# A change to a kernel

A Trainium2 kernel in raw Bass. Each change is traced through the code before it is run; then its result is given, and at the end why.

## The inputs

From the reference program:

~~~python
D_MODEL = 1024
BATCH = 1
SEQ = 256
DEPTH = 2
PLE_DIM = 256
CHUNK = 128
EPS = 1e-6
N_BRANCH = 2
M_HEADS = 4
M_QK = 128
M_V = 256
M_INNER = M_HEADS * M_V
S_INNER = 2 * D_MODEL
S_HEADDIM = 64
S_HEADS = S_INNER // S_HEADDIM
S_GROUPS = 4
S_STATE = 128
S_CONV = 4
S_CONV_DIM = S_INNER + 2 * S_GROUPS * S_STATE
D_FF = 2816
SPLIT_SIZES = (M_HEADS * M_QK, M_HEADS * M_QK, M_INNER, M_INNER, M_HEADS, M_HEADS,
               S_INNER, S_CONV_DIM, S_HEADS, N_BRANCH * D_MODEL)
D_IN = 2 * M_HEADS * M_QK + 2 * M_INNER + 2 * M_HEADS + S_INNER + S_CONV_DIM + S_HEADS + N_BRANCH * D_MODEL
kernel_name = "hybrid_mlstm_ssd_macaron_trunk"
~~~

The reference program's inputs, by name, type and shape:

~~~text
x: float32 [1, 256, 1024]
p: float32 [2, 1, 256, 256]
g_ffn1: float32 [2, 1024]
w1_ffn1: float32 [2, 1024, 2816]
w3_ffn1: float32 [2, 1024, 2816]
w2_ffn1: float32 [2, 2816, 1024]
g_mix: float32 [2, 1024]
w_in: float32 [2, 1024, 10280]
b_igate: float32 [2, 4]
b_fgate: float32 [2, 4]
g_mlstm_head: float32 [2, 4, 256]
conv_w: float32 [2, 4, 3072]
conv_b: float32 [2, 3072]
dt_bias: float32 [2, 32]
a_log: float32 [2, 32]
d_skip: float32 [2, 32]
g_ssm_out: float32 [2, 2048]
w_branch_a: float32 [2, 1024, 1024]
w_branch_b: float32 [2, 2048, 1024]
w_out: float32 [2, 1024, 1024]
g_ffn2: float32 [2, 1024]
w1_ffn2: float32 [2, 1024, 2816]
w3_ffn2: float32 [2, 1024, 2816]
w2_ffn2: float32 [2, 2816, 1024]
g_ple: float32 [2, 1024]
w_ple_gate: float32 [2, 1024, 1024]
w_ple: float32 [2, 256, 1024]
g_final: float32 [1024]
~~~

## The kernel

This version passes the check below. Parts that the changes do not touch are left out, as marked.

~~~python
from contextlib import ExitStack
import concourse.bass as bass
from concourse import mybir
F32 = mybir.dt.float32
F32R = mybir.dt.float32r
BF16 = mybir.dt.bfloat16
ALU = mybir.AluOpType
ACT = mybir.ActivationFunctionType
AX_X = mybir.AxisListType.X
P = 128
EPS = 1e-6
RING = 3
def trunk(nc, T, out):
    DEPTH, D, FF = T["w1_ffn1"].shape
    S = T["x"].shape[1]
    CH = 128
    NC = S // CH
    D_IN = T["w_in"].shape[2]
    MH = T["b_igate"].shape[1]
    MV = T["g_mlstm_head"].shape[2]
    MQK = 128
    SH = T["dt_bias"].shape[1]
    SI = T["g_ssm_out"].shape[1]
    HP = SI // SH
    SCONV, CDIM = T["conv_w"].shape[1:]
    NG = 4
    EH = SH // NG
    PLE = T["p"].shape[3]
    KD = D // P
    NP = 2 * P
    FT = FF // NP
    assert NC == 2 and MH == NG and MV == 2 * P and EH * HP == 4 * P and PLE == 2 * P and S == NP
    assert D_IN == 2 * MH * MQK + 2 * MH * MV + 2 * MH + SI + CDIM + SH + 2 * D
    C_Q, C_K = 0, MH * MQK
    C_V = 2 * MH * MQK
    C_O = C_V + MH * MV
    C_IF = C_O + MH * MV
    C_Z = C_IF + 2 * MH
    C_X = C_Z + SI
    C_B = C_X + SI
    C_C = C_B + NG * P
    C_DT = C_X + CDIM
    C_G = C_DT + SH
    U_FFN = 3 * FT
    GU = 9
    BC, QK, X01, X23, V, Z0, Z1, O, GA = range(GU)
    K_MIX = U_FFN
    K_GB = K_MIX + NG * GU
    K_MERGE = K_GB + 4
    K_OUT = K_MERGE + 12
    K_FFN2 = K_OUT + 4
    K_PLE = K_FFN2 + U_FFN
    NU = K_PLE + 4
    NE = NG * GU + 4
    assert NU % RING == 0 and GU % RING == 0 and U_FFN % RING == 0 and FT % 2 == 1
    ctx = ExitStack()
    with ctx:
        top = [nc.sbuf_base + 64 if isinstance(nc.sbuf_base, int) else 1024]
        top[0] = (top[0] + 63) // 64 * 64
        def at(name, shape, dt, off):
            n = 1
            for d in shape[1:]:
                n *= d
            n *= 2 if dt == BF16 else 4
            return nc.alloc_sbuf_tensor_at(name, shape, dt, offset=off), off + (n + 31) // 32 * 32
        def sb(name, shape, dt=F32):
            t, top[0] = at(name, shape, dt, top[0])
            return t
# ... lines 69 to 78 left out
        U_HI, U_LO = (u_hi, u_hi, ha_hi, ha_hi), (u_lo, u_lo, ha_lo, ha_lo)
# ... lines 80 to 111 left out
        gcw = sb("gcw", [P, SCONV, 6])
        gcb = sb("gcb", [P, 6])
# ... lines 114 to 132 left out
        xcv, a = at("xcv", [P, 4, S], F32, a)
        bcv, a = at("bcv", [P, 2, S], F32, a)
        R, _ = at("R", [P, 2, 2, 2, P], F32R, a)
        cs, a = at("cs", [P, EH, P], F32, a)
# ... lines 137 to 148 left out
        st, a = at("st", [P, EH * HP], F32, a)
        xin, a = at("xin", [P, 2, 2, S + 3], F32, a)
        zth, a = at("zth", [P, 2, S], F32, a)
        vtok, a = at("vtok", [P, NC, 258], F32, a)
# ... lines 153 to 182 left out
        r_f, a5 = at("r_f", [MH, S], F32, a5)
        r_b, a5 = at("r_b", [MH, S], F32, a5)
        r_w, a5 = at("r_w", [MH, S], F32, a5)
        r_m, a5 = at("r_m", [MH, S], F32, a5)
        r_x, a5 = at("r_x", [MH, 6, P], F32, a5)
        assert a5 <= late_end
        top_all = max(a, a2, a3, a4, a5)
        assert top_all <= nc.sbuf_usable_end
        bank = [ctx.enter_context(nc.psum_tensor(f"bank{i}", [P, 512], F32)) for i in range(8)]
        def two(b):
            return bank[b][:, :].rearrange("p (m s) -> p m s", m=2)
        def half(q):
            return slice(q * (D // 2), (q + 1) * (D // 2))
        def chunk(c):
            return slice(c * P, (c + 1) * P)
        def four(x):
            return x[:, :, :].rearrange("p a b -> p (a b)").rearrange("p (k m) -> p k m", k=4)
        def rows(x):
            return x[:, :, :].rearrange("p a b -> p (a b)").rearrange("p (k m) -> p k m", k=2)
        names = """up0_done h1T_done res_done uT_done gate_done y_out_ready rB_ready z_tanh o_tanh gate_tanh evac par_ready rdiag_ready rB_done ydiag_ready yB_done yB_ready wsm_hi_ready wsm_ready pre_row_ready pre_ready acs_exp cs_ready y_done ysum_ready
            gtk_ready w_raw0 w_raw1 w_raw2 w_hi w_lo unit_done const_ready in_loaded par_loaded
            wsm_loaded p_loaded out_stored rows_done par_tr h_ready sq_ready var_ready rms_ready
             u_hi_ready u_lo_ready silu_done prod_done h1_hi_ready h1_ready small_done x_abs sp_exp
            dA_ready ea_ready cum_done cum_exp row_tr row_ready row_back tok_ready r_built seg_done exp_done
            conv_done tanh_done cv_ready scores_done d_ready p_exp pm_ready sct_ready cb_done cbm_done
            btok_ready m_ready xtr_done xw_ready heads_done cst_ready num0_ready yi_done im_done st_ready
            inter_ready num1_ready nsq_ready hvar_ready hrms_ready hn_ready hnT_done y_ready zth_ready
            ha32_ready ha_hi_ready ha_ready group_ready group_free ysq_ready yb_hi_ready yb_ready yss_done
            yvar_ready yrms_ready merge_read mrg_ready m_hi_ready m_lo_ready ple_tanh pt_done pt_ready pp_done
            pp_ready g_fin_loaded row_bcast dve_chain pool_chain""".split()
        sem = {n: ctx.enter_context(nc.semaphore(n)) for n in names}
        w_raw = [sem["w_raw0"], sem["w_raw1"], sem["w_raw2"]]
        block = ctx.enter_context(nc.Block())
        class Chain:
            def __init__(self, eng, s):
                self.eng, self.s, self.n = eng, s, 0
            def add(self, ins):
                ins.then_inc(self.s, 1)
                self.n += 1
            def wait(self):
                if self.n:
                    self.eng.wait_ge(self.s, self.n)
            def clear(self):
                if self.n:
                    self.eng.wait_ge(self.s, self.n)
                    self.eng.sem_clear(self.s)
                self.n = 0
        @block.sync
        def _(sp):
            def load(k, slot, src, dst, lay):
                sp.wait_ge(sem["w_lo"], lay * NU + k + 1)
                n = src.shape[1] // 2
                sp.dma_start(dst[:, 0:n], src[:, 0:n]).then_inc(w_raw[slot], 16)
                sp.dma_start(dst[:, n:], src[:, n:]).then_inc(w_raw[slot], 16)
            def cols(w, lay, c0, slot):
                src = w[lay].rearrange("(k p) m -> p k m", p=P)[:, :, c0:c0 + NP]
                return src, raw[slot][:, :, :]
            def dcols(w, lay, c0, slot):
                src = w[lay].rearrange("(k p) m -> p k m", p=P)[:, :, bass.ds(c0, NP)]
                return src, raw[slot][:, :, :]
            def wide(k, w, lay, rows0, c0):
                slot = k % RING
                sp.wait_ge(sem["w_lo"], lay * NU + k + 1)
                src = w[lay].rearrange("(k p) m -> p k m", p=P)[:, rows0:rows0 + 4, c0:c0 + 512]
                dst = four(raw[slot])
                sp.dma_start(dst[:, 0:2], src[:, 0:2]).then_inc(w_raw[slot], 16)
                sp.dma_start(dst[:, 2:4], src[:, 2:4]).then_inc(w_raw[slot], 16)
            def pair(k, slot, w1, w3, lay, rows0, c0):
                sp.wait_ge(sem["w_lo"], lay * NU + k + 1)
                dst = four(raw[slot])
                for i, w in enumerate((w1, w3)):
                    src = w[lay].rearrange("(k p) m -> p k m", p=P)[:, rows0:rows0 + 4, bass.ds(c0, NP)]
                    sp.dma_start(dst[:, :, i * NP:(i + 1) * NP], src).then_inc(w_raw[slot], 16)
            def tall(k, slot, w, lay, j):
                src = w[lay, bass.ds(j * NP, NP), :].rearrange("(k p) m -> p k m", p=P)
                load(k, slot, src, rows(raw[slot]), lay)
            def ffn(k0, w1, w3, w2, lay):
                for r in range(2):
                    pair(k0 + r, (k0 + r) % RING, w1, w3, lay, 4 * r, 0)
                for j in range(FT - 1):
                    a, b, c = [(k0 + 2 + r) % RING for r in range(3)]
                    pair(k0 + 2 + j * 3, a, w1, w3, lay, 0, (j + 1) * NP)
                    pair(k0 + 3 + j * 3, b, w1, w3, lay, 4, (j + 1) * NP)
                    tall(k0 + 4 + j * 3, c, w2, lay, j)
                tall(k0 + U_FFN - 1, (k0 + U_FFN - 1) % RING, w2, lay, FT - 1)
            W = T["w_in"]
# ... lines 269 to 273 left out
                    def two_cols(p, ca):
                        s = (K_MIX + p) % RING
                        wv = W[lay].rearrange("(k p) m -> p k m", p=P)
                        sp.wait_ge(sem["w_lo"], lay * NU + g * GU + (K_MIX + p + 1))
                        sp.dma_start(raw[s][:, :, 0:P], wv[:, :, bass.ds(ca, P)]).then_inc(w_raw[s], 16)
                        sp.dma_start(raw[s][:, :, P:NP], wv[:, :, bass.ds(ca + NG * P, P)]).then_inc(w_raw[s], 16)
                    def one(p, c):
                        s = (K_MIX + p) % RING
                        load(K_MIX + g * GU + p, s, *dcols(W, lay, c, s), lay)
# ... lines 283 to 314 left out
        def _(pool):
# ... lines 316 to 331 left out
            ch.clear()
            def power(n, ready, src, done, dst):
                pool.wait_ge(sem[ready], n)
                g_.tensor_tensor(dst, src, m_half[:, :].broadcast_to([P, dst.shape[1]]), ALU.pow).then_inc(sem[done], 1)
            def row_norm(n):
                power(n + 1, "var_ready", var[:, :], "rms_ready", rms[:, :])
            for lay in range(DEPTH):
                row_norm(lay * 4)
                row_norm(lay * 4 + 1)
                with nc.gpsimd.Fori(0, NG) as g:
                    G = pool.snap(lay * NG + g)
# ... lines 343 to 349 left out
                    g_.tensor_copy(gdk[:, :], dcol[:, bass.ds(g * 4, 4)])
                    g_.tensor_copy(ghn[:, :], par[:, bass.ds(g * 2 + 136, 2)]).then_inc(sem["group_ready"], 1)
                    for c in range(NC):
                        for b in range(4):
# ... lines 354 to 362 left out
                        if c == 0:
                            pool.wait_ge(sem["tok_ready"], lay * 2 + 2)
                            g_.tensor_copy(gtk[:, :].unsqueeze(2), tokc[:, :, bass.ds(g, 1)]).then_inc(sem["gtk_ready"], 1)
                    pool.wait_ge(sem["p_exp"], G + 1)
                    g_.tensor_tensor(pm[:, :, :], pm[:, :, :], tri_le[:, :].unsqueeze(1).broadcast_to([P, NC, P]),
                                     ALU.mult).then_inc(sem["pm_ready"], 1)
                    pool.wait_ge(sem["cbm_done"], G + 1)
                    for c in range(NC):
                        pool.wait_ge(sem["exp_done"], G * 4 + (2 * c + 2))
# ... lines 372 to 388 left out
        def _(act):
# ... lines 390 to 403 left out
            def hi(lay, k, k3, slot):
                act.wait_ge(w_raw[slot], (lay * (NU // RING) + k3 + 1) * 32)
                act.wait_ge(sem["unit_done"], lay * NU + k + 1)
                a_.activation(whi[slot][:, :, :], raw[slot][:, :, :], ACT.Copy).then_inc(sem["w_hi"], 1)
            def shi(lay, k):
                lay, k = lay + k // NU, k % NU
                if lay < DEPTH:
                    hi(lay, k, k // RING, k % RING)
            def features(lay, n, c, order):
                N = lay * 4 + n
                for q in range(2):
                    act.wait_ge(sem["uT_done"], N * 4 + 2 * c + q + 1)
                    for k in range(4 * q, 4 * q + 4):
                        a_.activation(U_HI[n][:, k, chunk(c)], bank[order[2 * c + q]][:, chunk(k % 4)], ACT.Copy,
                                      scale=par[:, 144 + 8 * n + k:145 + 8 * n + k]).then_inc(sem["u_hi_ready"], 1)
            def mean_square(lay, n, c):
                N = lay * 4 + n
                for q in range(2):
                    act.wait_ge(sem["h_ready"], N * 4 + (4 if c else 2 if n % 4 else 3))
                    if N + c:
                        act.wait_ge(sem["sq_ready"], N * 4 + 2 * c + q - 1)
                    a_.activation(squares[:, q, :], h[:, c, half(q)], ACT.Square, scale=(2 if n == 3 else 1) * D ** -0.5,
                                  accum_out=msq[:, q, c:c + 1]).then_inc(sem["sq_ready"], 1)
            def norm(lay, n, order, weights):
                features(lay, n, 0, order)
                if n == 1:
                    features(lay, n, 1, order)
                    weights()
                    mean_square(lay, n, 0)
                else:
                    weights()
                    mean_square(lay, n, 0)
                    features(lay, n, 1, order)
                mean_square(lay, n, 1)
            def row_scale(lay, n):
                act.wait_ge(sem["rB_done"], lay + 1)
                a_.activation(rB[:, :], bank[6][:, S:2 * S], ACT.Copy).then_inc(sem["rB_ready"], 1)
            def ffn(lay, f, k0):
                F = lay * 2 + f
                def silu(done_sem, done_value, c, b):
                    act.wait_ge(sem[done_sem], done_value)
                    a_.activation(sa[:, c, :], bank[6 - 2 * b + c][:, 0:NP], ACT.Silu,
                                  scale=rms[:, c:c + 1]).then_inc(sem["silu_done"], 1)
                def h1_high(n, b):
                    act.wait_ge(sem["h1T_done"], n)
                    a_.activation(h1_hi[b][:, :, :], two(6 - 2 * b), ACT.Copy).then_inc(sem["h1_hi_ready"], 1)
# ... lines 450 to 456 left out
                    def sh(r):
                        k = k0 + 4 + 3 * b + r
                        hi(lay, k + jj * 6, k // RING + jj * 2, k % RING)
                    sh(0)
                    h1_high(F * FT + j + 1, b)
                    sh(1)
                    silu("up0_done", F * FT + j + 2, 0, 1 - b)
                    silu("unit_done", lay * NU + jj * 6 + (3 * b + k0 + 3 + RING + 1), 1, 1 - b)
                    if last:
                        h1_high(F * FT + FT, 0)
                    sh(2)
                with nc.scalar.Fori(0, (FT - 3) // 2) as jj:
                    block(jj, 0)
                    block(jj, 1)
                block((FT - 3) // 2, 0)
                block((FT - 3) // 2, 1, last=True)
                norm(lay, 2 * f + 1, (4, 5, 6, 7), lambda: shi(lay, k0 + U_FFN + 1))
            def groups(lay):
                def body(g, first):
                    G = act.snap(lay * NG + g)
                    def step(p):
                        k = K_MIX + p + 2
                        hi(lay, g * GU + k, g * (GU // RING) + k // RING, k % RING)
                    def scaled(p):
                        act.wait_ge(sem["evac"], lay * NE + g * GU + (p + RING + 1))
                    def tanh_conv(i, dst):
                        act.wait_ge(sem["conv_done"], G * 3 + (i + 1))
                        a_.activation(cth[:, :, :], dst, ACT.Tanh).then_inc(sem["tanh_done"], 1)
                    def decay(c):
                        for b in range(2):
                            act.wait_ge(sem["seg_done"], G * 8 + (4 * c + 2 * b + 4))
                            a_.activation(seg[:, c, 4 * b:4 * b + 4, :],
                                          bank[4 + 2 * c + b][:, :].rearrange("p (e t) -> p e t", e=4),
                                          ACT.Exp).then_inc(sem["exp_done"], 1)
                    def decay_from_start():
                        for b in range(2):
                            act.wait_ge(sem["seg_done"], G * 8 + 10)
                            a_.activation(cs[:, 4 * b:4 * b + 4, :], bank[4 + b][:, :].rearrange("p (e t) -> p e t", e=4),
                                          ACT.Exp).then_inc(sem["acs_exp"], 1)
                    def score_exp():
                        act.wait_ge(sem["d_ready"], G + 1)
                        a_.activation(pm[:, :, :], pm[:, :, :], ACT.Exp, scale=-1.0).then_inc(sem["p_exp"], 1)
                    step(0)
                    step(1)
                    if first:
                        row_scale(lay, 1)
                    tanh_conv(0, bcv[:, :, :])
                    if first:
                        act.wait_ge(sem["x_abs"], lay + 1)
                        a_.activation(sp_b[:, :, :], sp_a[:, :, :], ACT.Exp, scale=-1.0).then_inc(sem["sp_exp"], 1)
                        act.wait_ge(sem["row_bcast"], 1)
                        a_.activation(e_a[:, :], row_all[:, lay, 40:72], ACT.Exp).then_inc(sem["ea_ready"], 1)
                    step(2)
                    if not first:
                        decay(0)
                    step(3)
                    if first:
                        act.wait_ge(sem["cum_done"], lay + 1)
                        a_.activation(w_end[:, :], bank[7][:, 0:SH], ACT.Exp).then_inc(sem["cum_exp"], 1)
                        decay(0)
                        act.wait_ge(sem["row_back"], lay + 1)
                        tk = bank[6][:, 0:24].rearrange("p (a h) -> p a h", a=6)
                        a_.activation(tokc[:, 0:2, :], tk[:, 0:2, :], ACT.Copy).then_inc(sem["tok_ready"], 1)
                        a_.activation(tokc[:, 2:6, :], tk[:, 2:6, :], ACT.Exp).then_inc(sem["tok_ready"], 1)
                        tanh_conv(1, xcv[:, 0:2, :])
                    else:
                        tanh_conv(1, xcv[:, 0:2, :])
                        score_exp()
                        decay(1)
                        decay_from_start()
                    step(4)
                    if first:
                        score_exp()
                    tanh_conv(2, xcv[:, 2:4, :])
                    if first:
                        decay(1)
                        decay_from_start()
                    act.wait_ge(sem["gtk_ready"], G + 1)
                    act.wait_ge(sem["cbm_done"], G + 1)
                    a_.activation(ktok[:, :], bank[5][:, 384:512], ACT.Copy, scale=gtk[:, 5:6])
                    a_.activation(btok[:, :], bank[5][:, 256:384], ACT.Copy).then_inc(sem["btok_ready"], 1)
                    step(5)
                    scaled(Z0)
                    a_.activation(zth[:, :, :], zs[:, 0:2, :], ACT.Tanh, scale=0.5).then_inc(sem["z_tanh"], 1)
                    step(6)
                    act.wait_ge(sem["heads_done"], G + 1)
                    a_.activation(cst[:, 0:257], bank[3][:, 0:257], ACT.Copy).then_inc(sem["cst_ready"], 1)
                    a_.activation(num[:, 0, 0:257], bank[4][:, 0:257], ACT.Copy).then_inc(sem["num0_ready"], 1)
                    step(7)
                    scaled(Z1)
                    act.wait_ge(sem["zth_ready"], G * 2 + 1)
                    a_.activation(zth[:, :, :], zs[:, 2:4, :], ACT.Tanh, scale=0.5).then_inc(sem["z_tanh"], 1)
                    act.wait_ge(sem["im_done"], G + 1)
                    a_.activation(inter[:, 0:257], bank[3][:, 0:257], ACT.Copy, scale=gtk[:, 4:5]).then_inc(sem["inter_ready"], 1)
                    act.wait_ge(sem["yi_done"], G + 1)
                    a_.activation(st[:, :], bank[4][:, :], ACT.Copy).then_inc(sem["st_ready"], 1)
                    act.wait_ge(sem["num1_ready"], G + 1)
                    for c in range(NC):
                        squares = (pm, scT)[c][:, :, :].rearrange("p a b -> p (a b)")
                        i = a_.activation(squares, num[:, c, 0:MV], ACT.Square, accum_out=nss[:, c:c + 1])
                    i.then_inc(sem["nsq_ready"], 1)
                    step(8)
                    scaled(O)
                    a_.activation(osg[:, :, :], osg[:, :, :], ACT.Tanh, scale=0.5).then_inc(sem["o_tanh"], 1)
                    act.wait_ge(sem["ha32_ready"], G + 1)
                    a_.activation(ha_hi[:, bass.ds(g * 2, 2), :], osg[:, :, :], ACT.Copy).then_inc(sem["ha_hi_ready"], 1)
                    act.wait_ge(sem["y_ready"], G + 1)
                    a_.activation(zs[:, :, :], y_feat[:, bass.ds(g * 4, 4), :], ACT.Square).then_inc(sem["ysq_ready"], 1)
                    scaled(GA)
                    a_.activation(gate_a[:, bass.ds(g * 2, 2), :], gate_a[:, bass.ds(g * 2, 2), :], ACT.Tanh,
                                  scale=0.5).then_inc(sem["gate_tanh"], 1)
                body(0, True)
                with nc.scalar.Fori(1, NG) as g:
                    body(g, False)
            for lay in range(DEPTH):
# ... lines 572 to 585 left out
                for q in range(4):
                    shi(lay, K_GB + q + 2)
                    for t in range(4 * q, 4 * q + 4):
                        i = a_.activation(yb_hi[:, t, :], y_feat[:, t, :], ACT.Copy, scale=par[:, 120 + t:121 + t])
                    i.then_inc(sem["yb_hi_ready"], 1)
                    act.wait_ge(sem["evac"], lay * NE + (NG * GU + q + RING + 1))
                    a_.activation(gate_b[:, 2 * q:2 * q + 2, :], gate_b[:, 2 * q:2 * q + 2, :], ACT.Tanh, scale=0.5)\
                        .then_inc(sem["gate_tanh"], 1)
                act.wait_ge(sem["yB_done"], lay + 1)
# ... lines 595 to 615 left out
                def gate(done_sem, done_value, c, q):
                    act.wait_ge(sem[done_sem], done_value)
                    a_.activation(gate_t[c][:, :], bank[2 * c + q][:, :], ACT.Tanh, scale=rms[:, c:c + 1])\
                        .then_inc(sem["ple_tanh"], 1)
# ... lines 620 to 640 left out
        def _(dve):
# ... lines 642 to 651 left out
            def lo(lay, k, slot):
                dve.wait_ge(sem["w_hi"], lay * NU + k + 1)
                v_.tensor_tensor(wlo[slot][:, :, :], raw[slot][:, :, :], whi[slot][:, :, :].bitcast(F32),
                                 ALU.subtract).then_inc(sem["w_lo"], 1)
            def slo(lay, k):
                lay, k = lay + k // NU, k % NU
                if lay < DEPTH:
                    lo(lay, k, k % RING)
            def done(lay, k):
                dve.wait_ge(sem["unit_done"], lay * NU + k + (RING + 1))
            def scale_column(sums, scale, ready):
                for c in range(NC):
                    ch.add(v_.scalar_tensor_tensor(out=mdiag[:, c, :], in0=sums[:, c * P:(c + 1) * P], scalar=scale,
                                                   in1=ident[:, :], op0=ALU.mult, op1=ALU.mult,
                                                   accum_out=var[:, c:c + 1]))
                ch.wait()
                v_.tensor_scalar(var[:, :], var[:, :], EPS, None, ALU.add).then_inc(sem[ready], 1)
            def scale_diagonal(ready):
                for c in range(NC):
                    i = v_.tensor_scalar(rdiag[:, c, :], ident[:, :], rms[:, c:c + 1], None, ALU.mult)
                i.then_inc(sem[ready], 1)
            def variance(lay, n):
                N = lay * 4 + n
                dve.wait_ge(sem["sq_ready"], N * 4 + 4)
                v_.scalar_tensor_tensor(out=var[:, :], in0=msq[:, 0, :], scalar=(4 if n == 3 else 1) * EPS, in1=msq[:, 1, :],
                                        op0=ALU.add, op1=ALU.add).then_inc(sem["var_ready"], 1)
            def low(lay, n, c, order):
                N = lay * 4 + n
                for k in range(KD):
                    dve.wait_ge(sem["u_hi_ready"], N * 16 + c * KD + k // 4 * 4 + 4)
                    v_.scalar_tensor_tensor(out=U_LO[n][:, k, chunk(c)], in0=bank[order[2 * c + k // 4]][:, chunk(k % 4)],
                                            scalar=par[:, 144 + 8 * n + k:145 + 8 * n + k],
                                            in1=U_HI[n][:, k, chunk(c)].bitcast(F32), op0=ALU.mult, op1=ALU.subtract)\
                        .then_inc(sem["u_lo_ready"], 1)
            def residual(c, q):
                v_.scalar_tensor_tensor(out=h[:, c, half(q)], in0=bank[2 * c + q][:, :], scalar=0.5, in1=h[:, c, half(q)],
                                        op0=ALU.mult, op1=ALU.add).then_inc(sem["h_ready"], 1)
# ... lines 689 to 701 left out
            def row_scale(lay, n):
                variance(lay, n)
                dve.wait_ge(sem["rms_ready"], lay * 4 + n + 1)
                scale_diagonal("rdiag_ready")
            def by_token(x):
                return x.unsqueeze(1).broadcast_to([P, 2, S])
            def ffn(lay, f, k0):
                F = lay * 2 + f
                def product(n, done_sem, done_value, c, b):
                    dve.wait_ge(sem[done_sem], done_value)
                    dve.wait_ge(sem["silu_done"], n)
                    v_.scalar_tensor_tensor(out=h1f[:, c, :], in0=bank[6 - 2 * b + c][:, NP:2 * NP], scalar=rms[:, c:c + 1],
                                            in1=sa[:, c, :], op0=ALU.mult, op1=ALU.mult).then_inc(sem["prod_done"], 1)
                def h1_low(n, b):
                    dve.wait_ge(sem["h1_hi_ready"], n)
                    v_.tensor_tensor(h1_lo[b][:, :, :], two(6 - 2 * b), h1_hi[b][:, :, :].bitcast(F32),
                                     ALU.subtract).then_inc(sem["h1_ready"], 1)
# ... lines 719 to 724 left out
                def block(jj, b, last=False):
                    j = jj * 2 + b
                    k = k0 + 4 + 3 * b
                    lo(lay, jj * 6 + k, k % RING)
                    h1_low(F * FT + j + 1, b)
                    lo(lay, jj * 6 + (k + 1), (k + 1) % RING)
                    product(F * FT * 2 + j * 2 + 3, "up0_done", F * FT + j + 2, 0, 1 - b)
                    product(F * FT * 2 + j * 2 + 4, "unit_done", lay * NU + jj * 6 + (3 * b + k0 + 3 + RING + 1), 1, 1 - b)
                    if last:
                        h1_low(F * FT + FT, 0)
                    lo(lay, jj * 6 + (k + 2), (k + 2) % RING)
# ... lines 736 to 802 left out
                ch.add(v_.scalar_tensor_tensor(out=r_x[:, 2:4, :], in0=r_b[:, :].rearrange("p (c t) -> p c t", c=NC),
                                               scalar=-1.0, in1=r_m[:, :].rearrange("p (c t) -> p c t", c=NC),
                                               op0=ALU.mult, op1=ALU.subtract))
                ch.add(v_.tensor_scalar(r_x[:, 4, :], r_m[:, P:], m_start[:, :], -1.0, ALU.subtract, ALU.mult))
                ch.add(v_.tensor_scalar(r_x[:, 5, :], r_w[:, 0:P], r_m[:, P - 1:P], None, ALU.subtract))
                v_.tensor_tensor(M4[:, :, :], r_m[:, :].unsqueeze(1).broadcast_to([MH, MH, S]),
                                 ident[0:MH, 0:MH].unsqueeze(2).broadcast_to([MH, MH, S]),
                                 ALU.mult).then_inc(sem["row_ready"], 1)
            def groups(lay):
                v_.memset(xin[:, :, :, 0:3], 0.0)
                ch.add(v_.memset(vtok[:, :, MV:MV + 1], 1.0))
                def body(g, first):
                    G = dve.snap(lay * NG + g)
                    def step(p):
                        k = K_MIX + p + 2
                        lo(lay, g * GU + k, k % RING)
                    def unit_done(p):
                        dve.wait_ge(sem["unit_done"], lay * NU + g * GU + (K_MIX + p + RING + 1))
                    def evac(p, dst):
                        unit_done(p)
                        v_.tensor_tensor(dst, two(p % 3), by_token(rB[:, :]), ALU.mult).then_inc(sem["evac"], 1)
                    def taken(p):
                        dve.wait_ge(sem["evac"], lay * NE + g * GU + (p + RING + 1))
                    def conv(i, buf, tiles, dst):
                        for j in range(SCONV):
                            for q, t in enumerate(tiles):
                                src = xin[:, buf, q, j:j + S]
                                if j == 0:
                                    ins = v_.tensor_scalar(dst[:, q, :], src, gcw[:, 0, t:t + 1], gcb[:, t:t + 1],
                                                           ALU.mult, ALU.add)
                                else:
                                    ins = v_.scalar_tensor_tensor(out=dst[:, q, :], in0=src, scalar=gcw[:, j, t:t + 1],
                                                                  in1=dst[:, q, :], op0=ALU.mult, op1=ALU.add)
                                if j < SCONV - 1 or q == 0:
                                    ch.add(ins)
                                else:
                                    ins.then_inc(sem["conv_done"], 1)
                            if j < SCONV - 1:
                                ch.wait()
                    def silu(i, dst):
                        dve.wait_ge(sem["tanh_done"], G * 3 + (i + 1))
                        v_.scalar_tensor_tensor(out=dst, in0=cth[:, :, :], scalar=1.0, in1=dst,
                                                op0=ALU.add, op1=ALU.mult).then_inc(sem["cv_ready"], 1)
                    heads = bass.ds(g * EH, EH)
                    def per_head(col):
                        return col.unsqueeze(2).broadcast_to([P, EH, HP])
                    def split_heads(x):
                        return x.rearrange("p (e d) -> p e d", e=EH)
                    def distances():
                        dve.wait_ge(sem["gtk_ready"], G + 1)
                        dve.wait_ge(sem["scores_done"], G + 1)
                        for c in range(NC):
                            i = v_.tensor_scalar(pm[:, c, :], bank[3][:, S + c * P:S + (c + 1) * P], gtk[:, c:c + 1],
                                                 0.0, ALU.subtract, ALU.max)
                        i.then_inc(sem["d_ready"], 1)
                    def mask_cb():
                        dve.wait_ge(sem["cb_done"], G + 1)
                        v_.tensor_tensor(cbm[:, :, :], bank[5][:, 0:S].rearrange("p (c t) -> p c t", c=NC),
                                         tri_le[:, :].unsqueeze(1).broadcast_to([P, NC, P]), ALU.mult)\
                            .then_inc(sem["cbm_done"], 1)
                    def weigh_scores():
                        dve.wait_ge(sem["pm_ready"], G + 1)
                        v_.tensor_tensor(scT[:, :, :], pm[:, :, :], bank[3][:, 0:S].rearrange("p (c t) -> p c t", c=NC),
                                         ALU.mult).then_inc(sem["sct_ready"], 1)
                    step(0)
                    step(1)
                    if first:
                        row_scale(lay, 1)
                        dve.wait_ge(sem["rB_ready"], lay + 1)
                        dve.wait_ge(sem["small_done"], lay + 1)
                        v_.tensor_tensor(pre_row[:, :], bank[7][0:40, 0:S], rB[0:40, :], ALU.mult)\
                            .then_inc(sem["pre_row_ready"], 1)
                    dve.wait_ge(sem["group_ready"], G + 1)
                    evac(BC, xin[:, 0, :, 3:])
                    taken(BC)
                    conv(0, 0, (0, 1), bcv[:, :, :])
                    unit_done(QK)
                    v_.scalar_tensor_tensor(out=qT[:, :], in0=bank[1][:, 0:S], scalar=MQK ** -0.5, in1=rB[:, :],
                                            op0=ALU.mult, op1=ALU.mult)
                    v_.tensor_tensor(kT[:, :], bank[1][:, S:2 * S], rB[:, :], ALU.mult).then_inc(sem["evac"], 1)
                    silu(0, bcv[:, :, :])
                    if first:
                        softplus_gates(lay)
                        step(2)
                        gate_rows(lay)
                    else:
                        step(2)
                        distances()
                    step(3)
                    evac(X01, xin[:, 1, :, 3:])
                    taken(X01)
                    conv(1, 1, (2, 3), xcv[:, 0:2, :])
                    silu(1, xcv[:, 0:2, :])
                    if not first:
                        weigh_scores()
                    else:
                        distances()
                    evac(X23, xin[:, 0, :, 3:])
                    taken(X23)
                    conv(2, 0, (4, 5), xcv[:, 2:4, :])
                    unit_done(V)
                    for c in range(NC):
                        i = v_.tensor_scalar(vtok[:, c, 0:MV], bank[1][:, c * MV:(c + 1) * MV], rms[:, c:c + 1],
                                             None, ALU.mult)
                    i.then_inc(sem["evac"], 1)
                    silu(2, xcv[:, 2:4, :])
                    if first:
                        weigh_scores()
# ... lines 911 to 1062 left out
                def gated(n, c, q):
                    dve.wait_ge(sem["ple_tanh"], n)
                    ch.add(v_.scalar_tensor_tensor(out=gate_t[c][:, :], in0=gate_t[c][:, :], scalar=1.0,
                                                   in1=p_proj[:, c, half(q)], op0=ALU.add, op1=ALU.mult))
                    ch.wait()
                    v_.tensor_tensor(h[:, c, half(q)], gate_t[c][:, :], h[:, c, half(q)], ALU.add).then_inc(sem["h_ready"], 1)
# ... lines 1069 to 1094 left out
        def _(pe):
            mm = nc.tensor.matmul
            def weights(lay, k):
                pe.wait_ge(sem["w_lo"], lay * NU + k + (RING + 1))
            def zero_bank(b):
                mm(bank[b][:, :], zeros[:, :], zeros[:, :].unsqueeze(1).broadcast_to([P, 4, P]), start=True,
                   stop=False, skip_group_check=True)
# ... lines 1102 to 1114 left out
            def tok(slot, b, xh, xl, between=None):
                for c in range(NC):
                    if c and between:
                        between()
                    o = bank[b][:, c * NP:(c + 1) * NP]
                    cs = slice(c * P, (c + 1) * P)
                    for k in range(KD):
                        mm(o, xh[:, k, cs], whi[slot][:, k, :], start=(k == 0), stop=False)
                        mm(o, xh[:, k, cs], wlo[slot][:, k, :], start=False, stop=False)
                        i = mm(o, xl[:, k, cs], whi[slot][:, k, :], start=False, stop=(k == KD - 1))
                i.then_inc(sem["unit_done"], 1)
            def transposed(N, c, q, b, ready):
                pe.wait_ge(sem["h_ready"], N * 4 + ready)
                for t in range(4):
                    ins = nc.tensor.transpose(bank[b][:, chunk(t)], h[:, c, (4 * q + t) * P:(4 * q + t + 1) * P], ident[:, :])
                ins.then_inc(sem["uT_done"], 1)
            def across(o, xh, xl, wh, wl, start, stop):
                mm(o, xh, wh, start=start, stop=False, skip_group_check=True)
                mm(o, xh, wl, start=False, stop=False, skip_group_check=True)
                return mm(o, xl, wh, start=False, stop=stop, skip_group_check=True)
            def wide(slot, b, c, x2, rows0, start, stop, ready=None):
                for k in range(4):
                    if ready is not None:
                        pe.wait_ge(sem["u_lo_ready"], ready + c * KD + rows0 + k + 1)
                    i = across(bank[b][:, :], x2[0][:, rows0 + k, chunk(c)], x2[1][:, rows0 + k, chunk(c)],
                               four(whi[slot])[:, k, :], four(wlo[slot])[:, k, :],
                               start and k == 0, stop and k == 3)
                return i
            def tall(slot, c, q, xh, xl, start, stop):
                for k in range(2):
                    i = across(bank[2 * c + q][:, :], xh[:, k, chunk(c)], xl[:, k, chunk(c)],
                               rows(whi[slot])[:, k, half(q)], rows(wlo[slot])[:, k, half(q)],
                               start and k == 0, stop and k == 1)
                return i
            def norm_rows(lay, n):
                pe.wait_ge(sem["rdiag_ready"], lay + 1)
                for c in range(NC):
                    ins = mm(bank[6][:, S + c * P:S + (c + 1) * P], ones[:, :], rdiag[:, c, :], start=True, stop=True)
                ins.then_inc(sem["rB_done"], 1)
            def ffn(lay, f, k0):
                F = lay * 2 + f
                N = lay * 4 + 2 * f
                s = [(k0 + r) % RING for r in range(3)]
                x2 = (U_HI[2 * f], U_LO[2 * f])
                def down(slot, b, c, q, stop=False):
                    return tall(slot, c, q, h1_hi[b], h1_lo[b], False, stop)
                def h1_transposed(n, b):
                    pe.wait_ge(sem["prod_done"], n)
                    for k in range(2):
                        for c in range(NC):
                            i = nc.tensor.transpose(bank[6 - 2 * b][:, k * S + c * P:k * S + (c + 1) * P],
                                                    h1f[:, c, k * P:(k + 1) * P], ident[:, :])
                    i.then_inc(sem["h1T_done"], 1)
# ... lines 1168 to 1212 left out
            def small(lay):
                pe.wait_ge(sem["wsm_ready"], lay + 1)
                for k in range(KD):
                    for q, (w, x) in enumerate(((wsm_hi, u_hi), (wsm_hi, u_lo), (wsm_lo, u_hi))):
                        i = mm(bank[7][0:40, 0:S], w[:, k, :], x[:, k, :], start=(k + q == 0), stop=(k == KD - 1 and q == 2))
                i.then_inc(sem["small_done"], 1)
            def small_back(lay):
                pe.wait_ge(sem["pre_row_ready"], lay + 1)
                for c in range(NC):
                    i = mm(bank[7][:, c * 40:(c + 1) * 40], pre_row[:, c * P:(c + 1) * P], ident[0:40, 0:40],
                           start=True, stop=True)
                i.then_inc(sem["pre_ready"], 1)
            def gates(lay):
                pe.wait_ge(sem["dA_ready"], lay + 1)
                mm(bank[7][:, 0:SH], tri_gt[:, :], dA[:, 0, :], start=True, stop=True).then_inc(sem["cum_done"], 1)
                for c in range(NC):
                    nc.tensor.transpose(bank[6][0:MH, c * P:(c + 1) * P], pre[:, c, 0:MH], ident[:, :])
                    i = nc.tensor.transpose(bank[6][0:MH, S + c * P:S + (c + 1) * P], spx[:, c, 0:MH], ident[:, :])
                i.then_inc(sem["row_tr"], 1)
            def gates_back(lay):
                pe.wait_ge(sem["row_ready"], lay + 1)
                for r in range(6):
                    i = mm(bank[6][:, r * MH:(r + 1) * MH], r_x[:, r, :], ident[0:MH, 0:MH], start=True, stop=True)
                i.then_inc(sem["row_back"], 1)
            def groups(lay):
                def body(g, first):
                    G = pe.snap(lay * NG + g)
                    def unit(p, kind):
                        weights(lay, g * GU + (K_MIX + p))
                        pe.wait_ge(sem["evac"], lay * NE + g * GU + (p + 1))
                        kind((K_MIX + p) % RING, p % 3, u_hi, u_lo)
                    def evac(p):
                        pe.wait_ge(sem["evac"], lay * NE + g * GU + (p + RING + 1))
                    def segments(c, half):
                        for b in (2 * half, 2 * half + 1):
                            pe.wait_ge(sem["r_built"], G * 8 + (4 * c + b + 1))
                            todo = [(4 + 2 * c + half, tri_gt_r)]
                            if c == 1:
                                pe.wait_ge(sem["exp_done"], G * 4 + (half + 1))
                                todo.append((4 + half, ones_r))
                            for bk, w in todo:
                                for q in range(2):
                                    i = mm(bank[bk][:, (b % 2) * S:(b % 2 + 1) * S], w[:, :],
                                           R[:, b % 2, q, :, :], start=(q == 0), stop=(q == 1))
                            i.then_inc(sem["seg_done"], 1)
                    def cb():
                        pe.wait_ge(sem["cv_ready"], G * 3 + 1)
                        pe.wait_ge(sem["acs_exp"], G * 2 + 2)
                        for c in range(NC):
                            cs_ = slice(c * P, (c + 1) * P)
                            mm(bank[5][:, cs_], bcv[:, 0, cs_], bcv[:, 1, cs_], start=True, stop=True)
                        nc.tensor.transpose(bank[5][:, 256:384], bcv[:, 0, 0:P], ident[:, :])
                        nc.tensor.transpose(bank[5][:, 384:512], kT[:, 0:P], ident[:, :]).then_inc(sem["cb_done"], 1)
                    def scores():
                        for c in range(NC):
                            cs_ = slice(c * P, (c + 1) * P)
                            mm(bank[3][:, cs_], kT[:, cs_], qT[:, cs_], start=True, stop=True)
                        mm(bank[3][:, S:2 * S], ones[0:MH, :], M4[:, bass.ds(g, 1), :].rearrange("p a b -> p (a b)"),
                           start=True, stop=True).then_inc(sem["scores_done"], 1)
                    if first:
                        transposed(lay * 4 + 1, 1, 0, 6, 4)
# ... lines 1274 to 1301 left out
                    unit(Z0, feat)
                    pe.wait_ge(sem["sct_ready"], G + 1)
                    pe.wait_ge(sem["btok_ready"], G + 1)
                    evac(V)
                    mm(bank[3][:, 0:257], ktok[:, :], vtok[:, 0, 0:257], start=True, stop=True)
                    mm(bank[4][:, 0:257], scT[:, 0, :], vtok[:, 0, 0:257], start=True, stop=True)
                    mm(bank[5][:, 0:257], scT[:, 1, :], vtok[:, 1, 0:257], start=True, stop=True)\
                        .then_inc(sem["heads_done"], 1)
                    pe.wait_ge(sem["cv_ready"], G * 3 + 3)
                    pe.wait_ge(sem["exp_done"], G * 4 + 4)
                    for c in range(NC):
# ... lines 1313 to 1354 left out
            for lay in range(DEPTH):
# ... lines 1356 to 1383 left out
                def out_unit(i, c, q, start=False, stop=False):
                    return tall((K_OUT + i) % RING, c, q, u_hi[:, 2 * i:2 * i + 2, :], u_lo[:, 2 * i:2 * i + 2, :], start, stop)
                def out_ready(i):
                    weights(lay, K_OUT + i)
                    pe.wait_ge(sem["m_lo_ready"], lay * 4 + i + 1)
# ... lines 1389 to 1428 left out
                N = lay * 4 + 3
# ... lines 1430 to 1448 left out
_INS = ["x", "p", "g_ffn1", "w1_ffn1", "w3_ffn1", "w2_ffn1", "g_mix", "w_in", "b_igate", "b_fgate", "g_mlstm_head",
        "conv_w", "conv_b", "dt_bias", "a_log", "d_skip", "g_ssm_out", "w_branch_a", "w_branch_b", "w_out", "g_ffn2",
        "w1_ffn2", "w3_ffn2", "w2_ffn2", "g_ple", "w_ple_gate", "w_ple", "g_final"]
def kernel(**inputs):
# ... lines 1453 to 1458 left out
    for name in _INS:
        a = _np.ascontiguousarray(inputs[name])
        arrays[f"in_{name}_dram"] = a
        tensors[name] = nc.dram_tensor(f"in_{name}_dram", a.shape, _mybir.dt.from_np(a.dtype),
                                       kind="ExternalInput").ap()
    out = nc.dram_tensor("out_0_dram", inputs["x"].shape, _mybir.dt.float32, kind="ExternalOutput").ap()
# ... lines 1465 to 1468 left out
~~~

## The check

Each version is built for the chip and then run in the instruction-level simulator with its race detector on. The run must end, and the outputs must be finite and agree with the reference within bounds. A version can fail by a data race, a semaphore race, a deadlock, NaN or inf, wrong values, a read of memory that it has not written, or a refusal by the build. The simulator fills memory that was never written with NaN and refuses most reads of bytes that still belong to an earlier tile. The race detector takes semaphore waits and drains, with what follows from them, as order. Queue order serves between TensorE's matmuls and transposes, except in the row-tile case below; on another engine it does not order a compute instruction's write after an earlier compute instruction's read, whatever the distance. It also counts as data races, when nothing orders them, two engines on one PSUM bank and 32-partition quadrant, reads included; two matmuls from different row tiles of one tiling mode into one bank and quadrant; and two Pool instructions in which different Q7 cores both read or both write the same 16 partitions, the cores being counted from each operand's start partition. A wait on an engine's compute instruction covers its earlier compute instructions. Most reads of SBUF or PSUM bytes last written under another tensor's name are refused, padding included.

## Change 1, to the kernel above

~~~diff
--- before.py
+++ after.py
@@ -204,7 +204,7 @@
             wsm_loaded p_loaded out_stored rows_done par_tr h_ready sq_ready var_ready rms_ready
              u_hi_ready u_lo_ready silu_done prod_done h1_hi_ready h1_ready small_done x_abs sp_exp
             dA_ready ea_ready cum_done cum_exp row_tr row_ready row_back tok_ready r_built seg_done exp_done
-            conv_done tanh_done cv_ready scores_done d_ready p_exp pm_ready sct_ready cb_done cbm_done
+            tap_done conv_done tanh_done cv_ready scores_done d_ready p_exp pm_ready sct_ready cb_done cbm_done
             btok_ready m_ready xtr_done xw_ready heads_done cst_ready num0_ready yi_done im_done st_ready
             inter_ready num1_ready nsq_ready hvar_ready hrms_ready hn_ready hnT_done y_ready zth_ready
             ha32_ready ha_hi_ready ha_ready group_ready group_free ysq_ready yb_hi_ready yb_ready yss_done
@@ -479,6 +479,13 @@
                         hi(lay, g * GU + k, g * (GU // RING) + k // RING, k % RING)
                     def scaled(p):
                         act.wait_ge(sem["evac"], lay * NE + g * GU + (p + RING + 1))
+                    def first_tap(i, p, buf, t0, dst):
+                        scaled(p)
+                        act.wait_ge(sem["group_ready"], G + 1)
+                        for q in range(2):
+                            ins = a_.activation(dst[:, q, :], xin[:, buf, q, 0:S], ACT.Identity,
+                                                bias=gcb[:, t0 + q:t0 + q + 1], scale=gcw[:, 0, t0 + q:t0 + q + 1])
+                        ins.then_inc(sem["tap_done"], 1)
                     def tanh_conv(i, dst):
                         act.wait_ge(sem["conv_done"], G * 3 + (i + 1))
                         a_.activation(cth[:, :, :], dst, ACT.Tanh).then_inc(sem["tanh_done"], 1)
@@ -500,6 +507,7 @@
                     step(1)
                     if first:
                         row_scale(lay, 1)
+                    first_tap(0, BC, 0, 0, bcv)
                     tanh_conv(0, bcv[:, :, :])
                     if first:
                         act.wait_ge(sem["x_abs"], lay + 1)
@@ -518,8 +526,10 @@
                         tk = bank[6][:, 0:24].rearrange("p (a h) -> p a h", a=6)
                         a_.activation(tokc[:, 0:2, :], tk[:, 0:2, :], ACT.Copy).then_inc(sem["tok_ready"], 1)
                         a_.activation(tokc[:, 2:6, :], tk[:, 2:6, :], ACT.Exp).then_inc(sem["tok_ready"], 1)
+                        first_tap(1, X01, 1, 2, xcv[:, 0:2, :])
                         tanh_conv(1, xcv[:, 0:2, :])
                     else:
+                        first_tap(1, X01, 1, 2, xcv[:, 0:2, :])
                         tanh_conv(1, xcv[:, 0:2, :])
                         score_exp()
                         decay(1)
@@ -527,6 +537,7 @@
                     step(4)
                     if first:
                         score_exp()
+                    first_tap(2, X23, 0, 4, xcv[:, 2:4, :])
                     tanh_conv(2, xcv[:, 2:4, :])
                     if first:
                         decay(1)
@@ -824,15 +835,12 @@
                     def taken(p):
                         dve.wait_ge(sem["evac"], lay * NE + g * GU + (p + RING + 1))
                     def conv(i, buf, tiles, dst):
-                        for j in range(SCONV):
+                        dve.wait_ge(sem["tap_done"], G * 3 + (i + 1))
+                        for j in range(1, SCONV):
                             for q, t in enumerate(tiles):
                                 src = xin[:, buf, q, j:j + S]
-                                if j == 0:
-                                    ins = v_.tensor_scalar(dst[:, q, :], src, gcw[:, 0, t:t + 1], gcb[:, t:t + 1],
-                                                           ALU.mult, ALU.add)
-                                else:
-                                    ins = v_.scalar_tensor_tensor(out=dst[:, q, :], in0=src, scalar=gcw[:, j, t:t + 1],
-                                                                  in1=dst[:, q, :], op0=ALU.mult, op1=ALU.add)
+                                ins = v_.scalar_tensor_tensor(out=dst[:, q, :], in0=src, scalar=gcw[:, j, t:t + 1],
+                                                              in1=dst[:, q, :], op0=ALU.mult, op1=ALU.add)
                                 if j < SCONV - 1 or q == 0:
                                     ch.add(ins)
                                 else:
~~~

### Trace

1. The diff, hunk by hunk.
 - Names: one new semaphore, `tap_done`, starting at 0.
 - ACT `groups`: new `first_tap(i, p, buf, t0, dst)`. It waits on `evac` and `group_ready`, reads `xin[:, buf, q, 0:S]`, `gcb` and `gcw[:, 0, ...]`, writes `dst[:, q, :]` and increments `tap_done`.
 - ACT calls: `(0, BC, 0, 0, bcv)`, `(1, X01, 1, 2, xcv[:, 0:2, :])` in both branches, `(2, X23, 0, 4, xcv[:, 2:4, :])`. Each stands directly before its `tanh_conv`.
 - DVE `conv`: waits `tap_done >= G*3 + (i+1)`, runs taps 1 to 3 only, and drops the j = 0 `tensor_scalar`, its two `ch.add` and one `ch.wait`.

2. Values. Tap 0 was `src*gcw[:,0,t] + gcb[:,t]` with src `xin[:, buf, q, 0:S]`. DVE tiles are (0,1), (2,3), (4,5) with buffers 0, 1, 0. ACT uses t0+q = 0,1 / 2,3 / 4,5 with buffers 0, 1, 0. ACTIVATE computes func(scale*in + bias), and Identity has the tightest budget in the Trainium skill's page on ScalarE. One rounding instead of two stays at fp32 level. The mapping matches exactly.

3. Operand legality. `gcw[:, 0, t:t+1]` and `gcb[:, t:t+1]` are [P,1] fp32 in SBUF, the per-partition pointer form that the ScalarE page gives for both scale and bias. `dst[:, q, :]` and the source are both [P, 256]. `bcv` is passed as a tensor and indexed `[:, q, :]`, which gives the same shape as the sliced form. Identity sits in every table set as filler beside tanh.

4. Does ACT see the written `xin`? `scaled(p)` waits `lay*NE + g*GU + (p+4)`, the same number as `taken(p)`. At lay 0, g 0: BC 4, X01 6, X23 7; at g = 3: BC 31; at lay 1, g 0: BC 44 (NE = 40). The increment sits on the DVE `tensor_tensor` that writes `xin[:, ..., 3:]`. The halo `xin[:, :, :, 0:3]` is memset earlier on DVE in the same layer, and a wait on an engine's compute instruction covers its earlier compute instructions. Both parts are closed.

5. Does ACT see `gcw`/`gcb`? The printed Pool copies end in the `group_ready` increment, and ACT waits G+1, as DVE does. The exact `gcw` copy lines are left out, but DVE read these tensors behind the same `group_ready` wait.

6. Write after read on `bcv` and `xcv`. Readers of the previous group's values are PE matmuls, DVE `silu`, ACT tanh and perhaps others in left-out lines. Formerly DVE issued its tap 0 right after `taken(p)`, with `evac(p)` just before it. ACT now waits for that same `evac`, so it inherits every order DVE held at that point, PE's `unit_done` included. Between `evac` and the old tap 0 there was no other wait that could be lost.
 ACT's own earlier read of `bcv` in `tanh_conv(0)` of group g-1: queue order would not serve here. The chain is `tanh_done` → DVE `silu(0)` → later DVE `evac(BC)` of g → ACT wait. The same chain holds for `xcv` through `silu(1)` and `silu(2)`.

7. Read after write into taps 1 to 3. DVE reads and rewrites `dst` after `tap_done`. The increment is on the q = 1 activation; q = 0 is earlier on the same engine and so covered. Counts: G = 0 gives 1, 2, 3; G = 1 gives 4, 5, 6; G = 7 gives 22, 23, 24. ACT makes three increments per body for 8 bodies. Only ACT increments and nothing clears, so no semaphore race.

8. Overwriting what ACT reads. DVE `evac(X23)` rewrites `xin` buffer 0 after `conv(0)` waited on tap 0. The next group's `evac(BC)` comes after `conv(2)`'s wait; `evac(X01)` for buffer 1 comes after the previous `conv(1)`. The layer 1 memset follows all of them. Pool's next rewrite of `gcw`/`gcb` must already be ordered after DVE's tap 3 read of `gcw`, which now follows `tap_done`. Its wait is left out, and any wait that covers that DVE read covers ACT too.

9. The removed chain parts. `ch.n` is two smaller per conv, on both the increment and the wait side. Waits remain after j = 1 and j = 2, so each in-place tap sees the former one. The dropped wait after j = 0 guarded the j = 0 to j = 1 dependence, now `tap_done`. The `vtok` memset is covered by a chain wait, well before `vtok`'s consumers. The chain's clears are in left-out lines and use the counted `n`.

10. Can `conv(i)` and ACT wait on each other? ACT's new waits stand just before `tanh_conv(i)`, whose `conv_done` already implied them. The new direction is DVE at `conv(i)` needing ACT to get there.
 - i = 0: ACT must pass `step(0)`, `step(1)` and, in the first body, `row_scale`. `step(1)` at k = K_MIX+3 needs unit BC done, which precedes DVE's `evac(BC)`. `rB_ready` comes from `row_scale` itself, before the tap. None needs `evac(QK)`, the only DVE signal between `conv(0)` and `silu(0)`.
 - i = 1: DVE goes straight from `conv(1)` to `silu(1)`, which already needed ACT past `decay(0)`, `row_back` and `tok_ready`. No signal but `conv_done` lies between.
 - i = 2: between `conv(2)` and `silu(2)` lies `evac(V)`. Does ACT need it before `first_tap(2)`?

11. For i = 2, `step(4)` is k = K_MIX+6 and needs unit X23 done, which DVE's `evac(X23)` already required. `score_exp` needs `d_ready`, issued by `distances()` before `evac(X23)` in both branches. In later bodies ACT also passes `decay(1)` and `decay_from_start()`, up to `seg_done` G*8+10. The PE calls of `segments` are partly left out, but `cb()` waits on `acs_exp`, and its results lead to `btok_ready`, awaited after `unit(Z0)` and before PE's printed `evac(V)`. So the segments come before that wait. `unit(V)` needs only `evac(QK)`, `unit(Z0)` only `evac(X01)`. In the printed lines nothing on this path asks for `evac(V)`.

12. ACT neighbours. `first_tap(1)` follows the `tokc` copies or `step(3)`, and `first_tap(2)` follows `step(4)` or `score_exp`; these write other tensors. `cth` is still protected: `conv_done(i)` comes after DVE's `silu(i-1)`. No PSUM bank is touched. The names list stays below the 256 semaphores on the core, of which some are reserved, and SBUF does not grow.

13. Weighing. No fault appears in the printed lines. The riskiest new access is ACT's write to `bcv`/`xcv` against the previous group's readers, closed by `act.wait_ge(sem["evac"], lay * NE + g * GU + (p + RING + 1))`. The remaining risk is the left-out PE order around `segments` for the third tap. The forecast is a pass.

Verdict before the run: it passes the check (chance of passing: 90 in 100).

### Result

The version passed the check. It also gave the right result on a Trainium2 chip.

## Why change 1 passed

A near version deadlocked:

~~~text
DeadlockException: Deadlock detected!
simulate(): machine quiescent with 14 timeline(s) still parked — deadlock:
  Core 0: DVE waits for ACT, ACT waits for DVE.
  The program has branches, so an instruction said to be still to come may never run.
  Core 0: DVE is stuck at I-3372 (TensorTensor, kernel.py:668): w_hi (Sem129) is 45 and must be >= 46. ACT I-1670 (Activation, kernel.py:407) adds 1 on each pass of its loop, and ACT is stuck in that loop at I-1675; 99 more instructions would add to it.
[cut]
~~~

From that version to this one:

~~~diff
--- before.py
+++ after.py
@@ -505,11 +505,8 @@
                         a_.activation(pm[:, :, :], pm[:, :, :], ACT.Exp, scale=-1.0).then_inc(sem["p_exp"], 1)
                     step(0)
+                    step(1)
                     if first:
-                        step(1)
                         row_scale(lay, 1)
-                        first_tap(0, BC, 0, 0, bcv)
-                    else:
-                        first_tap(0, BC, 0, 0, bcv)
-                        step(1)
+                    first_tap(0, BC, 0, 0, bcv)
                     tanh_conv(0, bcv[:, :, :])
                     if first:
@@ -521,5 +518,4 @@
                     if not first:
                         decay(0)
-                        first_tap(1, X01, 1, 2, xcv[:, 0:2, :])
                     step(3)
                     if first:
@@ -534,4 +530,5 @@
                         tanh_conv(1, xcv[:, 0:2, :])
                     else:
+                        first_tap(1, X01, 1, 2, xcv[:, 0:2, :])
                         tanh_conv(1, xcv[:, 0:2, :])
                         score_exp()
~~~

The easiest break was placement of `first_tap` among ACT's weight steps. It waits for `evac`, and DVE reaches `evac(BC, ...)` only after its own `step(0)` and `step(1)`, whose `lo` waits for `w_hi` from ACT's `hi`. ACT must therefore issue `step(1)` before `first_tap(0, BC, ...)`, and `step(3)` before `first_tap(1, X01, ...)`.

The near version reversed the first order in its `else` branch. With K_MIX = 33 and GU = 9, `step(1)` of group 1 in layer 0 is unit 9 + 33 + 1 + 2 = 45, so DVE needs `w_hi` 46. The message shows 45, with ACT stuck inside its loop. ACT's wait is not named; likely it is `scaled(BC)` for `evac` 9 + 0 + 4 = 13, which DVE issues only after that step.

`first_tap(1, X01, ...)` before `step(3)` made a second such cycle, never reached (not run).

In the passing version each tap stands immediately before its `tanh_conv`. That function's `conv_done` wait already required the same `evac`, so no `hi` waits for an `evac` that it did not already wait for. DVE's new `tap_done` wait is safe because nothing ACT needs before the tap comes from DVE after `conv`'s start. The rule comes from the code's in-order waits, confirmed by the message.

The trace in hindsight. Step 10 decided it: the new ACT waits "stand just before `tanh_conv(i)`, whose `conv_done` already implied them", and `step(1)` precedes the tap. Its account of i = 1 never names ACT's `step(3)` as having to precede the tap, though the adjacency covers it. Step 13 ranked the write to `bcv`/`xcv` as riskiest, while the near run broke on the order of `step` and tap. Steps 5, 8, 9 and 11 leaned in part on left-out lines: the `gcw` copies, Pool's rewrite wait, the chain clears and PE's `segments` calls. The result settles those doubts for the checked run.

To carry over. When an operation moves to another engine and brings a wait on its partner's progress, list every signal the partner needs to get there and check that the receiving engine issues each one before the new wait, in the loop body as well as the first pass.
